# Splitting the sample chunks' expert value rows between the tensor and vector engines

A Trainium2 kernel in raw Bass, reviewed for correctness before it was run.

## The reference

~~~python
import jax, jax.numpy as jnp
from jax import lax
import numpy as np
D_MODEL = 1024
BATCH = 1
SEQ = 128
DEPTH = 1
DEC_BATCH = 1
DEC_SEQ = 512
PAST_LEN = 128
GRID_W = 64
N_HEADS = 8
KV_HEADS = 2
HEAD_DIM = 128
Q_GROUP = N_HEADS // KV_HEADS
ATTN_WIDTH = N_HEADS * HEAD_DIM
KV_WIDTH = KV_HEADS * HEAD_DIM
WINDOW = 128
BLOCK = 128
ROPE_BASE = 10000.0
ROPE_AXIS_FREQS = HEAD_DIM // 4
LRU_WIDTH = 1024
LRU_BLOCKS = 8
LRU_BLOCK_W = LRU_WIDTH // LRU_BLOCKS
LRU_C = 8.0
CONV_W = 4
CONV_PAD_LEFT = 2
PEER_HEADS = 8
N_KEYS = 128
N_EXPERTS = N_KEYS * N_KEYS
PK_DIM = 256
PK_HALF = PK_DIM // 2
PEER_TOPK = 16
PEER_CHUNK = 128
NORM_EPS = 1e-6
NEG_INF = -1e30
IN_COLS = ATTN_WIDTH + 2 * KV_WIDTH + 2 * LRU_WIDTH + 2 * D_MODEL
IN_SPLITS = (ATTN_WIDTH,
             ATTN_WIDTH + KV_WIDTH,
             ATTN_WIDTH + 2 * KV_WIDTH,
             ATTN_WIDTH + 2 * KV_WIDTH + LRU_WIDTH,
             ATTN_WIDTH + 2 * KV_WIDTH + 2 * LRU_WIDTH,
             ATTN_WIDTH + 2 * KV_WIDTH + 2 * LRU_WIDTH + D_MODEL)
kernel_name = "hybrid_diffusion_prefix_step"
def rmsnorm(x, g):
    xf = x.astype(jnp.float32)
    y = xf * lax.rsqrt(jnp.mean(xf * xf, axis=-1, keepdims=True) + NORM_EPS)
    return (y * g.astype(jnp.float32)).astype(x.dtype)
def adaln(cond, w_ada, b_ada):
    m = jax.nn.silu(cond) @ w_ada + b_ada
    return [t[:, None, :] for t in jnp.split(m, 6, axis=-1)]
def rope_2d(x):
    S = x.shape[1]
    rows = S // GRID_W
    row = jnp.repeat(jnp.arange(rows, dtype=jnp.float32), GRID_W)
    col = jnp.tile(jnp.arange(GRID_W, dtype=jnp.float32), rows)
    inv = ROPE_BASE ** (-jnp.arange(ROPE_AXIS_FREQS, dtype=jnp.float32) / ROPE_AXIS_FREQS)
    ang = jnp.concatenate([row[:, None] * inv, col[:, None] * inv], axis=-1)
    cos = jnp.cos(ang)[None, :, None, :].astype(x.dtype)
    sin = jnp.sin(ang)[None, :, None, :].astype(x.dtype)
    x1, x2 = jnp.split(x, 2, axis=-1)
    return jnp.concatenate([x1 * cos - x2 * sin, x1 * sin + x2 * cos], axis=-1)
def attend_block(q, k, v, mask, sink):
    s = jnp.einsum('bqkgd,bskd->bkgqs', q, k).astype(jnp.float32) * (HEAD_DIM ** -0.5)
    if mask is not None:
        s = jnp.where(mask, s, NEG_INF)
    sink_col = jnp.broadcast_to(sink.astype(jnp.float32).reshape(1, KV_HEADS, Q_GROUP, 1, 1),
                                s.shape[:-1] + (1,))
    p = jax.nn.softmax(jnp.concatenate([s, sink_col], axis=-1), axis=-1)[..., :-1]
    o = jnp.einsum('bkgqs,bskd->bqkgd', p.astype(v.dtype), v)
    return o.reshape(o.shape[0], o.shape[1], ATTN_WIDTH)
def context_attention(q, k, v, sink):
    B, S = q.shape[:2]
    nb = S // BLOCK
    qb = jnp.moveaxis(q.reshape(B, nb, BLOCK, KV_HEADS, Q_GROUP, HEAD_DIM), 1, 0)
    o = lax.map(lambda qi: attend_block(qi, k, v, None, sink), qb)
    return jnp.moveaxis(o, 0, 1).reshape(B, S, ATTN_WIDTH)
def latent_attention(q, k, v, k_ctx, v_ctx, sink):
    B, S = q.shape[:2]
    nb = S // BLOCK
    Sc = k_ctx.shape[1]
    def windows(t):
        tp = jnp.pad(t, ((0, 0), (BLOCK, BLOCK), (0, 0), (0, 0)))
        tp = tp.reshape(B, nb + 2, BLOCK, KV_HEADS, HEAD_DIM)
        w = jnp.concatenate([tp[:, :-2], tp[:, 1:-1], tp[:, 2:]], axis=2)
        return jnp.moveaxis(w, 1, 0)
    kw, vw = windows(k), windows(v)
    qb = jnp.moveaxis(q.reshape(B, nb, BLOCK, KV_HEADS, Q_GROUP, HEAD_DIM), 1, 0)
    qi_idx = jnp.arange(BLOCK)[:, None]
    kj_idx = jnp.arange(3 * BLOCK)[None, :]
    band = jnp.abs(qi_idx + BLOCK - kj_idx) <= WINDOW
    ctx_ok = jnp.ones((BLOCK, Sc), dtype=bool)
    def one(args):
        qi, ki, vi, n = args
        kpos = (n - 1) * BLOCK + kj_idx
        valid = band & (kpos >= 0) & (kpos < S)
        mask = jnp.concatenate([valid, ctx_ok], axis=-1)
        keys = jnp.concatenate([ki, k_ctx], axis=1)
        vals = jnp.concatenate([vi, v_ctx], axis=1)
        return attend_block(qi, keys, vals, mask, sink)
    o = lax.map(one, (qb, kw, vw, jnp.arange(nb)))
    return jnp.moveaxis(o, 0, 1).reshape(B, S, ATTN_WIDTH)
def dwconv(x, w, b):
    S = x.shape[1]
    xp = jnp.pad(x, ((0, 0), (CONV_PAD_LEFT, CONV_W - 1 - CONV_PAD_LEFT), (0, 0)))
    y = b
    for t in range(CONV_W):
        y = y + xp[:, t:t + S] * w[t]
    return y
def blockdiag(x, w):
    xs = x.reshape(x.shape[:-1] + (LRU_BLOCKS, LRU_BLOCK_W))
    return jnp.einsum('bsnd,nde->bsne', xs, w).reshape(x.shape)
def _lin_combine(left, right):
    a1, b1 = left
    a2, b2 = right
    return a1 * a2, a2 * b1 + b2
def rglru_dir(xc, w_a, b_a, w_i, b_i, lam, h0, reverse):
    xf = xc.astype(jnp.float32)
    if reverse:
        xf = jnp.flip(xf, axis=1)
    r = jax.nn.sigmoid(blockdiag(xf, w_a.astype(jnp.float32)) + b_a.astype(jnp.float32))
    ig = jax.nn.sigmoid(blockdiag(xf, w_i.astype(jnp.float32)) + b_i.astype(jnp.float32))
    log_a = -LRU_C * r * jax.nn.softplus(-lam.astype(jnp.float32))
    a = jnp.exp(log_a)
    bterm = jnp.sqrt(-jnp.expm1(2.0 * log_a)) * ig * xf
    bterm = bterm.at[:, 0].add(a[:, 0] * h0.astype(jnp.float32))
    _, h = lax.associative_scan(_lin_combine, (a, bterm), axis=1)
    final = h[:, -1]
    if reverse:
        h = jnp.flip(h, axis=1)
    return h.astype(xc.dtype), final.astype(xc.dtype)
def rglru_branch(xr, conv_w, conv_b, w_a, b_a, w_i, b_i, lam, h0_f, h0_b):
    xc = dwconv(xr, conv_w, conv_b)
    hf, hf_last = rglru_dir(xc, w_a[0], b_a[0], w_i[0], b_i[0], lam[0], h0_f, False)
    hb, hb_last = rglru_dir(xc, w_a[1], b_a[1], w_i[1], b_i[1], lam[1], h0_b, True)
    return hf + hb, hf_last, hb_last
def peer(h, w_q, sub_keys, u_tab, v_tab):
    shape = h.shape
    xt = h.reshape(-1, PEER_CHUNK, D_MODEL)
    def chunk(x):
        q = (x @ w_q).reshape(PEER_CHUNK, PEER_HEADS, 2, PK_HALF)
        s = jnp.einsum('chpd,hpnd->chpn', q, sub_keys).astype(jnp.float32)
        st, it = lax.top_k(s, PEER_TOPK)
        cand = (st[:, :, 0, :, None] + st[:, :, 1, None, :]).reshape(PEER_CHUNK, PEER_HEADS, -1)
        cidx = (it[:, :, 0, :, None] * N_KEYS + it[:, :, 1, None, :]).reshape(PEER_CHUNK, PEER_HEADS, -1)
        best, pos = lax.top_k(cand, PEER_TOPK)
        eidx = jnp.take_along_axis(cidx, pos, axis=-1)
        g = jax.nn.softmax(best, axis=-1)
        act = jax.nn.gelu(jnp.einsum('chkd,cd->chk', u_tab[eidx], x).astype(jnp.float32))
        return jnp.einsum('chk,chkd->cd', (g * act).astype(x.dtype), v_tab[eidx])
    return lax.map(chunk, xt).reshape(shape)
def trunk_layer(x, cond, p, cache):
    sh_a, sc_a, g_a, sh_f, sc_f, g_f = adaln(cond, p['w_ada'], p['b_ada'])
    B, S = x.shape[:2]
    h = rmsnorm(x, p['norm_attn_g']) * (1.0 + sc_a) + sh_a
    z = h @ p['w_in']
    q, k, v, xr, xg, ga, gr = jnp.split(z, IN_SPLITS, axis=-1)
    q = q.reshape(B, S, N_HEADS, HEAD_DIM)
    k = k.reshape(B, S, KV_HEADS, HEAD_DIM)
    v = v.reshape(B, S, KV_HEADS, HEAD_DIM)
    if cache is None:
        attn = context_attention(q, k, v, p['attn_sink'])
        h0_f = jnp.zeros((B, LRU_WIDTH), x.dtype)
        h0_b = jnp.zeros((B, LRU_WIDTH), x.dtype)
    else:
        k_ctx, v_ctx, h0_f, h0_b = cache
        attn = latent_attention(rope_2d(q), rope_2d(k), v, k_ctx, v_ctx, p['attn_sink'])
    rnn, hf_last, hb_last = rglru_branch(xr, p['conv_w'], p['conv_b'], p['lru_w_a'], p['lru_b_a'],
                                         p['lru_w_i'], p['lru_b_i'], p['lru_lambda'], h0_f, h0_b)
    a_out = attn @ p['w_attn_o']
    r_out = (rnn * jax.nn.gelu(xg)) @ p['w_rnn_o']
    mix = (jax.nn.sigmoid(ga) * a_out + jax.nn.sigmoid(gr) * r_out) @ p['w_out']
    x = x + g_a * mix
    h = rmsnorm(x, p['norm_ffn_g']) * (1.0 + sc_f) + sh_f
    x = x + g_f * peer(h, p['peer_w_q'], p['peer_keys'], p['peer_u'], p['peer_v'])
    return x, k, v, hf_last, hb_last
def setup_inputs(seed: int = 0) -> dict:
    key = jax.random.key(seed)
    ks = jax.random.split(key, 32)
    def nrm(k, shape, s):
        return s * jax.random.normal(k, shape, jnp.float32)
    u = jax.random.uniform(ks[20], (DEPTH, 2, LRU_WIDTH), jnp.float32, 0.9, 0.999)
    sig = u ** (1.0 / LRU_C)
    lru_lambda = jnp.log(sig) - jnp.log1p(-sig)
    return {
        "x_prompt": nrm(ks[0], (BATCH, SEQ, D_MODEL), 1.0),
        "x_sample": nrm(ks[1], (DEC_BATCH, DEC_SEQ, D_MODEL), 1.0),
        "c": nrm(ks[2], (DEC_BATCH, D_MODEL), 1.0),
        "cache_k": nrm(ks[3], (DEC_BATCH, DEPTH, PAST_LEN, KV_HEADS, HEAD_DIM), 1.0),
        "cache_v": nrm(ks[4], (DEC_BATCH, DEPTH, PAST_LEN, KV_HEADS, HEAD_DIM), 1.0),
        "state_h_fwd": nrm(ks[5], (DEC_BATCH, DEPTH, LRU_WIDTH), 0.5),
        "state_h_bwd": nrm(ks[6], (DEC_BATCH, DEPTH, LRU_WIDTH), 0.5),
        "c_ctx": nrm(ks[7], (D_MODEL,), 1.0),
        "norm_attn_g": 1.0 + nrm(ks[8], (DEPTH, D_MODEL), 0.05),
        "norm_ffn_g": 1.0 + nrm(ks[9], (DEPTH, D_MODEL), 0.05),
        "final_g": 1.0 + nrm(ks[10], (D_MODEL,), 0.05),
        "w_ada": nrm(ks[11], (DEPTH, D_MODEL, 6 * D_MODEL), D_MODEL ** -0.5),
        "b_ada": nrm(ks[12], (DEPTH, 6 * D_MODEL), 0.02),
        "w_in": nrm(ks[13], (DEPTH, D_MODEL, IN_COLS), D_MODEL ** -0.5),
        "attn_sink": nrm(ks[14], (DEPTH, N_HEADS), 0.5),
        "conv_w": nrm(ks[15], (DEPTH, CONV_W, LRU_WIDTH), CONV_W ** -0.5),
        "conv_b": nrm(ks[16], (DEPTH, LRU_WIDTH), 0.02),
        "lru_w_a": nrm(ks[17], (DEPTH, 2, LRU_BLOCKS, LRU_BLOCK_W, LRU_BLOCK_W), LRU_BLOCK_W ** -0.5),
        "lru_b_a": nrm(ks[18], (DEPTH, 2, LRU_WIDTH), 0.1),
        "lru_w_i": nrm(ks[19], (DEPTH, 2, LRU_BLOCKS, LRU_BLOCK_W, LRU_BLOCK_W), LRU_BLOCK_W ** -0.5),
        "lru_b_i": nrm(ks[21], (DEPTH, 2, LRU_WIDTH), 0.1),
        "lru_lambda": lru_lambda,
        "w_attn_o": nrm(ks[22], (DEPTH, ATTN_WIDTH, D_MODEL), ATTN_WIDTH ** -0.5),
        "w_rnn_o": nrm(ks[23], (DEPTH, LRU_WIDTH, D_MODEL), LRU_WIDTH ** -0.5),
        "w_out": nrm(ks[24], (DEPTH, D_MODEL, D_MODEL), D_MODEL ** -0.5),
        "peer_w_q": nrm(ks[25], (DEPTH, D_MODEL, PEER_HEADS * PK_DIM), D_MODEL ** -0.5),
        "peer_keys": nrm(ks[26], (DEPTH, PEER_HEADS, 2, N_KEYS, PK_HALF), PK_HALF ** -0.5),
        "peer_u": nrm(ks[27], (DEPTH, N_EXPERTS, D_MODEL), D_MODEL ** -0.5),
        "peer_v": nrm(ks[28], (DEPTH, N_EXPERTS, D_MODEL), 0.5),
    }
def reference(x_prompt, x_sample, c, cache_k, cache_v, state_h_fwd, state_h_bwd, c_ctx,
              norm_attn_g, norm_ffn_g, final_g, w_ada, b_ada, w_in, attn_sink, conv_w, conv_b,
              lru_w_a, lru_b_a, lru_w_i, lru_b_i, lru_lambda, w_attn_o, w_rnn_o, w_out,
              peer_w_q, peer_keys, peer_u, peer_v):
    xp, xs = x_prompt, x_sample
    ks_out, vs_out, hf_out, hb_out = [], [], [], []
    for l in range(DEPTH):
        p = {
            'norm_attn_g': norm_attn_g[l], 'norm_ffn_g': norm_ffn_g[l],
            'w_ada': w_ada[l], 'b_ada': b_ada[l], 'w_in': w_in[l], 'attn_sink': attn_sink[l],
            'conv_w': conv_w[l], 'conv_b': conv_b[l],
            'lru_w_a': lru_w_a[l], 'lru_b_a': lru_b_a[l], 'lru_w_i': lru_w_i[l], 'lru_b_i': lru_b_i[l],
            'lru_lambda': lru_lambda[l], 'w_attn_o': w_attn_o[l], 'w_rnn_o': w_rnn_o[l], 'w_out': w_out[l],
            'peer_w_q': peer_w_q[l], 'peer_keys': peer_keys[l], 'peer_u': peer_u[l], 'peer_v': peer_v[l],
        }
        xp, k_l, v_l, hf_l, hb_l = trunk_layer(xp, c_ctx[None, :], p, None)
        ks_out.append(k_l)
        vs_out.append(v_l)
        hf_out.append(hf_l)
        hb_out.append(hb_l)
        xs, _, _, _, _ = trunk_layer(xs, c, p, (cache_k[:, l], cache_v[:, l],
                                                state_h_fwd[:, l], state_h_bwd[:, l]))
    y_prompt = rmsnorm(xp, final_g)
    y_sample = rmsnorm(xs, final_g)
    new_cache_k = jnp.stack(ks_out, axis=1)
    new_cache_v = jnp.stack(vs_out, axis=1)
    new_state_h_fwd = jnp.stack(hf_out, axis=1)
    new_state_h_bwd = jnp.stack(hb_out, axis=1)
    return (y_prompt, y_sample, new_cache_k, new_cache_v, new_state_h_fwd, new_state_h_bwd)
_drawn_inputs = setup_inputs
def setup_inputs(seed=0):
    import zlib
    import numpy as np
    out = dict(_drawn_inputs(seed))
    spreads = {}
    factors = {'cache_k': 3.556, 'cache_v': 3.646, 'attn_sink': 8.0, 'lru_b_a': 3.989}
    for name, (base, spread) in spreads.items():
        noise = np.random.default_rng([zlib.crc32(name.encode()), seed]).standard_normal(out[name].shape)
        drawn = base * np.exp(spread * noise) if base else spread * noise
        out[name] = __import__('jax').numpy.asarray(drawn.astype(out[name].dtype))
    for name, factor in factors.items():
        out[name] = (out[name] * factor).astype(out[name].dtype)
    return out
~~~

## The kernel before

This version passed the check below.

Parts that the change does not touch are left out, as marked.

~~~python
from contextlib import ExitStack
import concourse.bass as bass
from concourse import mybir
ALU = mybir.AluOpType
ACT = mybir.ActivationFunctionType
AX_X = mybir.AxisListType.X
F32 = mybir.dt.float32
U32 = mybir.dt.uint32
P = 128
GELU_C = 0.044715
GELU_S = 0.7978845608028654
NEG_BIG = -3.0e38
class Chain:
    def __init__(self, eng, sem):
        self.eng, self.sem, self.n = eng, sem, 0
    def mark(self, ins):
        self.n += 1
        ins.then_inc(self.sem, 1)
        return self.n
    def wait(self, n=None):
        self.eng.wait_ge(self.sem, self.n if n is None else n)
    def link(self, ins):
        self.mark(ins)
        self.wait()
def hybrid_step(nc, ins, outs, ada_scratch):
    y_prompt, y_sample, new_k, new_v, new_hf, new_hb = outs
    D = ins["w_in"].shape[1]
    KD = D // P
    HD = ins["cache_k"].shape[-1]
    NKV = ins["cache_k"].shape[-2]
    NH = ins["attn_sink"].shape[-1]
    G = NH // NKV
    KVW = NKV * HD
    LB = ins["lru_w_a"].shape[2]
    HP = ins["peer_keys"].shape[1] * 2
    PH = HP // 2
    NKEY = ins["peer_keys"].shape[3]
    TOPK = 16
    SLOTS = PH * TOPK
    EPS = 1e-6
    SCALE = float(HD) ** -0.5
    TC = 256
    C_Q, C_K, C_V = 0, NH * HD, NH * HD + KVW
    C_XR = C_V + KVW
    C_XG, C_GA = C_XR + D, C_XR + 2 * D
    C_GR = C_GA + D
    assert KVW == TC
    assert HD == P and NKEY == P and SLOTS == P and LB == KD
    TOK = [ins["x_prompt"].shape[1], ins["x_sample"].shape[1]]
    NT = [n // P for n in TOK]
    CH0 = [0, NT[0]]
    NCH = sum(NT)
    PHASES = (0, 1)
    CTX = TOK[1]
# ... lines 55 to 61 left out
    AHEAD = 4
# ... lines 63 to 68 left out
    NADA = ins["w_ada"].shape[2] // TC
# ... lines 70 to 80 left out
    for ph in PHASES:
# ... lines 82 to 141 left out
        for hp in range(HP):
            unit((ph, "pq", hp), 4 + hp % 2)
            if hp:
                unit((ph, "sc", hp - 1), (hp - 1) % 2)
                if ph == 0 and hp in ada_after:
                    unit(("ada", ada_after[hp]), 2)
        unit((ph, "sc", HP - 1), (HP - 1) % 2)
        if ph == 0:
            unit(("state",), 7)
    WR = 4
    tiles, last_unit = [], {}
    def tile(key, unit_key):
        tiles.append(key)
        last_unit[key] = unit_key
    tile(("keys",), ("keys", HP // 4 - 1))
    for n in ada_first:
        tile(("ada", n), ("ada", n))
    for ph in PHASES:
# ... lines 160 to 184 left out
        for i in range(0, HP, 2):
            tile((ph, "pq", i), (ph, "pq", i + 1))
            for hp in (i, i + 1):
                if ph == 0 and hp in ada_after:
                    tile(("ada", ada_after[hp]), ("ada", ada_after[hp]))
    slot = {key: i % WR for i, key in enumerate(tiles)}
    fill = {key: i // WR + 1 for i, key in enumerate(tiles)}
    def tile_source(key):
        if key == ("keys",):
            return ins["peer_keys"][0].rearrange("h t n d -> n (h t) d")
        if key[0] == "ada":
            w, c = ins["w_ada"][0], key[1] * TC
        else:
            ph, what, i = (*key, 0)[:3]
            w_in = ins["w_in"][0]
            w, c = {
                "xr": (w_in, C_XR + i * P), "xg": (w_in, C_XG + i * P),
                "gr": (w_in, C_GR + i * P), "ga": (w_in, C_GA + i * P),
                "k": (w_in, C_K), "v": (w_in, C_V), "q": (w_in, C_Q + i * P),
                "ro": (ins["w_rnn_o"][0], i * P), "ao": (ins["w_attn_o"][0], i * P),
                "out": (ins["w_out"][0], i * TC), "pq": (ins["peer_w_q"][0], i * P),
            }[what]
        return w.rearrange("(k p) n -> p k n", p=P)[:, :, c:c + TC]
    RING = 16
    C1 = CH0[1]
    steps = [[("u", C1)]] + [[("u", c + 1), ("v", c)] for c in range(C1, NCH - 1)] + [[("v", NCH - 1)]]
    PARTS = 4
    DIAGS = 4
    SOFT_AT = 72
    turns = [(*step[n % len(step)], n // len(step)) for step in steps for n in range(len(step) * SLOTS)]
    taken = {"u": 0, "v": 0}
    count_after = []
    for table, _, _ in turns:
        taken[table] += 1
        count_after.append(taken[table])
    RING0 = 5
    assert NT[0] == 1
    with ExitStack() as ctx:
        def sb(name, shape, dt=F32):
            return ctx.enter_context(nc.sbuf_tensor(name, shape, dt))
        def sem(name):
            return ctx.enter_context(nc.semaphore(name))
        N1 = TOK[1]
        TILE = KD * TC
        big = sb("big", [P, WR * TILE + 2 * KD * N1])
        w_tile = [big[:, s * TILE:(s + 1) * TILE].rearrange("p (k n) -> p k n", k=KD) for s in range(WR)]
        keys_tile = big[:, slot[("keys",)] * TILE:(slot[("keys",)] + 1) * TILE].rearrange("p (i d) -> p i d", i=HP)
        o_h = WR * TILE
        hT = big[:, o_h:o_h + KD * N1].rearrange("p (k n) -> p k n", k=KD)
        featT = big[:, o_h + KD * N1:o_h + 2 * KD * N1].rearrange("p (k n) -> p k n", k=KD)
        assert RING * D <= WR * TILE + 2 * KD * N1
        ring = [big[:, r * D:(r + 1) * D] for r in range(RING)]
        mix_region = sb("mix_region", [P, KD * N1])
        mixT = mix_region[:, :].rearrange("p (k n) -> p k n", k=KD)
        lru_w = mix_region[:, :].rearrange("p (w n e) -> p w n e", w=4, n=LB)
        top_v = mix_region[:, 0:4 * HP * TOPK].rearrange("p (t h k) -> p t h k", t=4, h=HP)
        top_i = mix_region[:, 4 * HP * TOPK:8 * HP * TOPK].bitcast(U32).rearrange("p (t h k) -> p t h k", t=4, h=HP)
        acc = [mix_region[:, (2 + i) * D:(3 + i) * D] for i in range(2)]
        assert 8 * HP * TOPK <= 2 * D
        work = sb("work", [P, 12 * N1])
# ... lines 245 to 255 left out
        pq_sb = [wk(0), wk(1)]
        diag = work[:, 0:DIAGS * P].rearrange("p (i n) -> p i n", i=DIAGS)
        cut = wk(2)
        cand = wk(4, 4)
        hot = wk(8, 4)
        b_ada = work[0:2, 0:NADA * TC]
        ada_sb = big[0:2, o_h:o_h + NADA * TC]
        assert NADA * TC <= 12 * N1 and NADA * TC <= 2 * KD * N1
        x_all = sb("x_all", [P, NCH, D])
        h2_all = sb("h2_all", [P, NCH, D])
        ada_late = {2: h2_all[0:2, C1 + 1:C1 + 3, :], 5: h2_all[0:2, C1:C1 + 1, :]}
        kT = sb("kT", [P, NKV, N1 + P])
        v_sb = sb("v_sb", [P, NT[1] + 1, KVW])
# ... lines 269 to 278 left out
        mod_a = sb("mod_a", [P, 2, KD])
        gf_row = sb("gf_row", [P, 2, D])
        final_row = sb("final_row", [P, D])
        sink = sb("sink", [P, NH])
# ... lines 283 to 291 left out
        state_out = sb("state_out", [2 * LB, P])
        eidx = sb("eidx", [P, NCH, SLOTS], U32)
        gw = sb("gw", [P, NCH, SLOTS])
        iota16 = sb("iota16", [P, TOPK])
        best = sb("best", [P, 3, SLOTS])
        pos = sb("pos", [P, 3, SLOTS], U32)
        sel = sb("sel", [P, 4, SLOTS])
        it_f = sb("it_f", [P, HP, TOPK])
        sred = sb("sred", [P, 2, PH])
        dots = sb("dots", [P, SLOTS])
        gel = sb("gel", [P, SLOTS])
        ring0_more = sb("ring0_more", [P, 2, D])
        ring0 = [h2_all[:, c, :] for c in range(C1 + 1, NCH)] + [ring0_more[:, i, :] for i in range(2)]
        assert len(ring0) == RING0
        acc0 = [gf_row[:, 1, :], final_row[:, :]]
        psum = [ctx.enter_context(nc.psum_tensor(f"bank{b}", [P, 512], F32)) for b in range(8)]
        def ps(key):
            return psum[bank[key]]
        bank_full = [sem(f"bank_full{b}") for b in range(8)]
        bank_free = [sem(f"bank_free{b}") for b in range(8)]
# ... lines 312 to 318 left out
            sem, ("vcols_ready", "silu_half", "silu_ready", "ada_ready"))
        lam_abs, lam_exp = sem("lam_abs"), sem("lam_exp")
        var_ready, std_ready, xn_ready = map(sem, ("var_ready", "std_ready", "xn_ready"))
        xc_ready, sq_ready, cub_ready, gtanh_ready = map(sem, ("xc_ready", "sq_ready", "cub_ready", "gtanh_ready"))
        e2_ready, w_ready, root_ready = map(sem, ("e2_ready", "w_ready", "root_ready"))
        lru_done = sem("lru_done")
        rg_ready, mix_ready = sem("rg_ready"), sem("mix_ready")
        v_ready = sem("v_ready")
        neg_ready, prob_ready, o_part, o_ready, attn_ready = map(
            sem, ("neg_ready", "prob_ready", "o_part", "o_ready", "attn_ready"))
        pT_ready = [sem("pT_even_ready"), sem("pT_odd_ready")]
        pq_ready = sem("pq_ready")
        state_ready, state_turned = sem("state_ready"), sem("state_turned")
        soft_ready, route_ready = sem("soft_ready"), sem("route_ready")
        bestdiff = sem("bestdiff")
        row_in = [sem(f"row_in{r}") for r in range(RING)]
        row0_in = [sem(f"row0_in{r}") for r in range(RING0)]
        slot0_used, sums0_done = sem("slot0_used"), sem("sums0_done")
        row_used = {"u": sem("u_row_used"), "v": sem("v_row_used")}
        gw_ready, diag_ready = sem("gw_ready"), sem("diag_ready")
        sums_full, sums_free = sem("sums_full"), sem("sums_free")
        dots_ready, gsq_ready, gcub_ready, gt_ready = map(sem, ("dots_ready", "gsq_ready", "gcub_ready", "gt_ready"))
        fvar_ready, fstd_ready, y_ready = sem("fvar_ready"), sem("fstd_ready"), sem("y_ready")
        saved = sem("saved")
        block = ctx.enter_context(nc.Block())
        V_C, V_G, V_LAM, V_BA, V_BI, V_CW, V_CB, V_SF = 0, 16, 24, 40, 56, 72, 104, 112
        def var1(ph, t):
            return t if ph == 0 else 2 * NT[0] + t
        def var2(ph, t):
            return NT[0] + t if ph == 0 else 2 * NT[0] + NT[1] + t
        o_units = [(ph, "o", q) for ph in PHASES for q in quads(ph)]
        ot_units = [(ph, "ot", q) for ph in PHASES for q in quads(ph)]
        def values_done(eng, Q, h):
            if h >= 2:
                eng.wait_ge(o_part, (G - 1) * Q + h - 1)
            elif Q:
                eng.wait_ge(bank_full[bank[o_units[Q - 1]]], use[o_units[Q - 1]])
        @block.sync
        def _(sp_):
# ... lines 358 to 371 left out
            def load_tile(key):
                i = tiles.index(key)
                if i >= WR:
                    u = last_unit[tiles[i - WR]]
                    sp_.wait_ge(bank_full[bank[u]], use[u])
                dst = keys_tile if key == ("keys",) else w_tile[slot[key]]
                sp_.dma_start(dst, tile_source(key)).then_inc(tile_full[slot[key]], 16)
            load_tile(("keys",))
# ... lines 380 to 389 left out
            sp_.dma_start(ada_late[5], ins["b_ada"][0:1, 5 * D:6 * D].partition_broadcast(2)).then_inc(bada_in, 16)
            sp_.dma_start(x_all[:, 0:NT[0], :], ins["x_prompt"][0].rearrange("(t p) d -> p t d", p=P)).then_inc(x_in, 16)
            sp_.dma_start(x_all[:, NT[0]:NCH, :], ins["x_sample"][0].rearrange("(t p) d -> p t d", p=P)).then_inc(x_in, 16)
            def load_lru():
                for w, name in enumerate(("lru_w_a", "lru_w_i")):
# ... lines 395 to 406 left out
            load_tile((0, "xr", 0))
            sp_.wait_ge(ada_ready, len(ada_first))
            sp_.dma_start(ada_scratch[:, 4 * D:5 * D], ada_sb[:, 4 * D:5 * D]).then_inc(ada_saved, 16)
            sp_.wait_ge(ada_saved, 32)
            for ph in PHASES:
                lo = tiles.index((0, "xr", 0)) + 1 if ph == 0 else tiles.index((1, "xr", 0))
                hi = tiles.index((1, "xr", 0)) if ph == 0 else len(tiles)
                for key in tiles[lo:hi]:
                    if key == (1, "xr", 4):
                        sp_.wait_ge(route_ready, CH0[ph])
                        load_lru()
                        sp_.wait_ge(ada_ready, NADA)
                        sp_.dma_start(ada_scratch[:, 5 * D:6 * D], h2_all[0:2, C1, :]).then_inc(ada_saved, 16)
                        sp_.wait_ge(ada_saved, 64)
                        sp_.dma_start(gf_row[:, 0, :], ada_scratch[0, 5 * D:6 * D].partition_broadcast(P)).then_inc(final_in, 16)
                    if key == (0, "ro", 2):
                        sp_.wait_ge(ada_ready, len(ada_first) + len(ada_lru))
                        sp_.dma_start(ada_scratch[:, 2 * D:4 * D].rearrange("p (c n) -> p c n", c=2), ada_late[2])\
                            .then_inc(ada_saved, 16)
# ... lines 426 to 438 left out
            sp_.wait_ge(sums0_done, 1)
            sp_.dma_start(gf_row[:, 1, :], ada_scratch[1, 5 * D:6 * D].partition_broadcast(P)).then_inc(final_in, 16)
            sp_.dma_start(final_row[:, :], ins["final_g"].partition_broadcast(P)).then_inc(final_in, 16)
            sp_.wait_ge(state_turned, 1)
            sp_.dma_start(new_hf[0, 0].rearrange("(r x) -> r x", x=P), state_out[0:LB, :]).then_inc(saved, 16)
            sp_.dma_start(new_hb[0, 0].rearrange("(r x) -> r x", x=P), state_out[LB:2 * LB, :]).then_inc(saved, 16)
            for c in range(NCH):
                dst = y_prompt[0, c * P:(c + 1) * P, :] if c < NT[0] else y_sample[0, (c - NT[0]) * P:(c - NT[0] + 1) * P, :]
                sp_.wait_ge(y_ready, c + 1)
                sp_.dma_start(dst, x_all[:, c, :]).then_inc(saved, 16)
            sp_.wait_ge(saved, 16 * (4 + NCH))
        @block.tensor
        def _(pe):
# ... lines 452 to 501 left out
            for ph in PHASES:
                N = TOK[ph]
# ... lines 504 to 594 left out
                def turn_values(i):
                    q = qs[i]
                    Q = NKV * CH0[ph] + i
# ... lines 598 to 604 left out
                for i, q in enumerate(qs):
                    n, kv = q
                    Q = NKV * CH0[ph] + i
# ... lines 608 to 611 left out
                    o = open_unit((ph, "o", q))
                    if i == len(qs) - 1:
                        merge_gate("ga", 0)
                    def values(h):
                        pe.wait_ge(pT_ready[h % 2], G // 2 * Q + h // 2 + 1)
                        for i_, b in enumerate(blocks):
                            last = nc.tensor.matmul(o[:, h * P:(h + 1) * P], pT[h % 2][:, i_ * P:(i_ + 1) * P],
                                                    v_sb[:, b, kv * P:(kv + 1) * P],
                                                    start=(i_ == 0), stop=(i_ == len(blocks) - 1))
                        if h == G - 1:
                            close_unit((ph, "o", q), last)
                        else:
                            last.then_inc(o_part, 1)
                    for h in range(G):
                        pe.wait_ge(prob_ready, G * Q + h + 1)
                        key = (ph, "pt", q, h)
                        u = open_unit(key)
                        for i_ in range(len(blocks)):
                            last = nc.tensor.transpose(u[:, i_ * P:(i_ + 1) * P],
                                                       sm_pair[Q % 2][:, h, i_ * P:(i_ + 1) * P], ident[:, :])
                        close_unit(key, last)
# ... lines 633 to 637 left out
                merge_gate("ga", 1)
                turn_values(len(qs) - 1)
                stage_left()
                for m in range(2, AHEAD):
# ... lines 642 to 646 left out
                def turn_h2(t):
                    pe.wait_ge(xn_ready, var2(ph, t) + 1)
                    for i in range(2):
                        u = open_unit((ph, "h2", t, i))
                        for k in range(4):
                            f = (4 * i + k) * P
                            last = nc.tensor.transpose(u[:, k * P:(k + 1) * P], h2_all[:, CH0[ph] + t, f:f + P], ident[:, :])
                        close_unit((ph, "h2", t, i), last)
                for t in range(NT[ph]):
                    for n in range(D // TC):
# ... lines 657 to 659 left out
                        for k in range(KD):
                            last = nc.tensor.matmul(u[:, 0:TC], mixT[:, k, t * P:(t + 1) * P], w[:, k, :],
                                                    start=(k == 0), stop=(k == KD - 1))
                        close_unit(key, last)
# ... lines 664 to 669 left out
                def scores(hp):
                    pe.wait_ge(pq_ready, HP * ph + hp + 1)
                    u = open_unit((ph, "sc", hp))
                    for t in range(NT[ph]):
                        last = nc.tensor.matmul(u[:, t * P:(t + 1) * P], pq_sb[hp % 2][:, t * P:(t + 1) * P],
                                                keysT[:, hp, :], start=True, stop=True)
                    close_unit((ph, "sc", hp), last)
                for hp in range(HP):
                    w = arrived((ph, "pq", hp - hp % 2))
                    feature_unit((ph, "pq", hp), w, (hp % 2) * P, featT)
                    if hp:
                        scores(hp - 1)
                        if ph == 0 and hp in ada_after:
                            adaln(ada_after[hp])
                scores(HP - 1)
                if ph == 0:
                    pe.wait_ge(state_ready, 2 * LB)
                    u = open_unit(("state",))
                    close_unit(("state",), nc.tensor.transpose(u[0:2 * LB, 0:P], state[:, :], ident[:, :]))
                end_stage()
            for turn, (table, c, k) in enumerate(turns):
                if table != "v":
                    continue
                r, n = turn % RING, count_after[turn]
                if k == 0 and c - C1 >= 2:
                    pe.wait_ge(sums_free, c - C1 - 1)
                pe.wait_ge(diag_ready, n)
                pe.wait_ge(row_in[r], 16 * (turn // RING + 1))
                for i in range(2):
                    last = nc.tensor.matmul(psum[2 * (c % 2) + i][:, :], diag[:, (n - 1) % DIAGS, :],
                                            ring[r][:, i * 512:(i + 1) * 512], start=(k == 0), stop=(k == SLOTS - 1))
                last.then_inc(row_used["v"], 1)
                if k == SLOTS - 1:
                    pe.drain().then_inc(sums_full, 1)
        @block.scalar
        def _(act):
            chain = Chain(act, act_chain)
            stage = [0]
            def full(key):
                act.wait_ge(bank_full[bank[key]], use[key])
                return ps(key)
            def end_stage():
                stage[0] += 1
                act.drain().then_inc(act_stage, 1)
                act.wait_ge(pe_stage, stage[0])
                act.wait_ge(dve_stage, stage[0])
            def run(out, in_, func, **kw):
                return nc.scalar.activation(out, in_, func, **kw)
            u = full(("vcols",))
            chain.link(run(vcols[:, :], u[:, 0:P], ACT.Identity))
            act.drain().then_inc(vcols_ready, 1)
# ... lines 721 to 723 left out
            u = full(("kctx",))
            chain.mark(run(kT[:, :, CTX:CTX + P], u[:, 0:KVW].rearrange("p (h s) -> p h s", h=NKV), ACT.Identity))
            chain.wait()
            act.drain().then_inc(bank_free[bank[("kctx",)]], 1)
# ... lines 728 to 732 left out
            def gelu_dots(c):
                act.wait_ge(dots_ready, c + 1)
                run(gel[:, :], dots[:, :], ACT.Square).then_inc(gsq_ready, 1)
                act.wait_ge(gcub_ready, c + 1)
                run(gel[:, :], gel[:, :], ACT.Tanh, scale=GELU_C * GELU_S).then_inc(gt_ready, 1)
# ... lines 738 to 740 left out
            for ph in PHASES:
                N = TOK[ph]
# ... lines 743 to 764 left out
                for j in range(LB):
                    B = LB * ph + j
                    if j + 1 < LB:
                        gelu_in(j + 1)
                    i = j + 1 - (LB - NKV)
                    if ph and 0 <= i < NKV:
                        u = full((ph, "v", i))
                        run(v_sb[:, 2 * i:2 * i + 2, :], u[:, :].rearrange("p (t n) -> p t n", t=2), ACT.Identity)\
# ... lines 773 to 815 left out
                def width(n):
                    return P if ph == 0 else (min(n + 1, NT[ph] - 1) - max(n - 1, 0) + 2) * P
                def exps(i):
                    Q = NKV * CH0[ph] + i
                    W = width(qs[i][0])
# ... lines 821 to 828 left out
                for i, q in enumerate(qs):
                    n, kv = q
                    Q = NKV * CH0[ph] + i
                    W = width(n)
                    for h in range(G):
# ... lines 834 to 837 left out
                        act.drain().then_inc(bank_free[bank[(ph, "pt", q, h)]], 1)
                    if i + 1 < len(qs):
                        exps(i + 1)
                    for j in ([i - 1] if i else []) + ([i] if i == len(qs) - 1 else []):
                        q = qs[j]
                        u = full((ph, "ot", q))
# ... lines 844 to 848 left out
                for t in range(NT[ph] + 1):
                    if t < NT[ph]:
                        v = var2(ph, t)
                        act.wait_ge(var_ready, v + 1)
                        run(nrm[:, v, 2:3], nrm[:, v, 1:2], ACT.Sqrt).then_inc(std_ready, 1)
                    for i in range(2 if t else 0):
                        u = full((ph, "h2", t - 1, i))
                        run(featT[:, 4 * i:4 * i + 4, (t - 1) * P:t * P], u[:, :].rearrange("p (k s) -> p k s", k=4),
                            ACT.Identity).then_inc(bank_free[bank[(ph, "h2", t - 1, i)]], 1)
                if ph == 0:
                    norm1(1)
                end_stage()
                for hp in range(HP):
                    u = full((ph, "pq", hp))
                    if hp >= 2:
                        s = (ph, "sc", hp - 2)
                        act.wait_ge(bank_full[bank[s]], use[s])
                    chain.link(run(pq_sb[hp % 2][:, 0:N], u[:, 0:N], ACT.Identity))
                    act.drain().then_inc(bank_free[bank[(ph, "pq", hp)]], 1)
                    act.drain().then_inc(pq_ready, 1)
                end_stage()
                if ph == 0:
                    soft(0)
            def diags(c, k0, k1):
                for k in range(k0, k1):
                    n = (c - C1) * SLOTS + k
                    if n >= DIAGS:
                        act.wait_ge(row_used["v"], n - DIAGS + 1)
                    run(diag[:, n % DIAGS, :], ident[:, :], ACT.Identity, scale=gw[:, c, k:k + 1]).then_inc(diag_ready, 1)
            soft(C1)
            for step in steps:
                v_chunk = [c for table, c in step if table == "v"]
                u_chunk = [c for table, c in step if table == "u"]
                for c in v_chunk:
                    act.wait_ge(gw_ready, c - C1 + 1)
                    diags(c, 0, SOFT_AT)
                if u_chunk and u_chunk[0] + 1 < NCH:
                    soft(u_chunk[0] + 1)
                for c in v_chunk:
                    diags(c, SOFT_AT, SLOTS)
                for c in u_chunk:
                    gelu_dots(c)
                if step is steps[0]:
                    final(0)
                for c in v_chunk:
                    final(c)
        @block.vector
        def _(dve):
            V = nc.vector
            chain = Chain(dve, dve_chain)
            link, mark = chain.link, chain.mark
            stage = [0]
            def full(key):
# ... lines 902 to 945 left out
            for i in range(HP // 4):
                u = full(("keys", i))
                mark(V.tensor_copy(keysT[:, 4 * i:4 * i + 4, :], u[:, :].rearrange("p (i n) -> p i n", i=4)))
                free(("keys", i))
            dve.wait_ge(bada_in, 48)
            def add_bias(n):
                u = full(("ada", n))
                c = n * TC
                if n in ada_first:
                    out, bias = ada_sb[:, c:c + TC], b_ada[:, c:c + TC]
                else:
                    at, c = (C1, n - 5 * per_c) if n in ada_topk else (C1 + 1 + (n // per_c - 2), n % per_c)
                    out = bias = h2_all[0:2, at, c * TC:(c + 1) * TC]
# ... lines 959 to 972 left out
            def serve(n):
                for _ in range(n):
# ... lines 975 to 979 left out
                    if s_ < SLOTS:
                        V.tensor_tensor_reduce(ring0[r], ring0[r], h2_all[:, 0, :], 1.0, 0.0, ALU.mult, ALU.add,
                                               dots[:, s_:s_ + 1]).then_inc(slot0_used, 1)
                    else:
                        a_, w_ = acc0[s_ % 2], gw[:, 0, s_ - SLOTS:s_ - SLOTS + 1]
                        if s_ < SLOTS + 2:
                            V.tensor_scalar(a_, ring0[r], w_, None, ALU.mult).then_inc(slot0_used, 1)
                        else:
                            dve.wait_ge(slot0_used, RING0 + s_ - 1)
                            V.scalar_tensor_tensor(a_, ring0[r], w_, a_, ALU.mult, ALU.add).then_inc(slot0_used, 1)
                    served[0] += 1
            def gelu_dots(c):
                if c == 0:
                    serve(SLOTS)
                    dve.wait_ge(slot0_used, RING0 + SLOTS)
                    gelu0[0] = True
                dve.drain().then_inc(dots_ready, 1)
# ... lines 997 to 1001 left out
                link(V.scalar_tensor_tensor(gw[:, c, :], gw[:, c, :], 0.5, gel[:, :], ALU.mult, ALU.mult))
            def add_sums(c, acc_):
                x = x_all[:, c, :]
                link(V.tensor_tensor(acc_[0], acc_[0], acc_[1], ALU.add))
# ... lines 1006 to 1033 left out
            def experts(c, h0, h1):
                nh = h1 - h0
                S = slice(h0 * TOPK, h1 * TOPK)
# ... lines 1037 to 1070 left out
            for ph in PHASES:
                N = TOK[ph]
# ... lines 1073 to 1094 left out
                def conv(j):
                    B = LB * ph + j
# ... lines 1097 to 1121 left out
                for j in range(LB):
                    B = LB * ph + j
# ... lines 1124 to 1180 left out
                def soft(q):
                    n = q[0]
                    kv = q[1]
                    Q = NKV * CH0[ph] + quads(ph).index(q)
                    W = P if ph == 0 else (min(n + 1, NT[ph] - 1) - max(n - 1, 0) + 2) * P
# ... lines 1186 to 1203 left out
                for i, q in enumerate(qs):
                    Q = NKV * CH0[ph] + i
                    n = q[0]
                    if i + 1 < len(qs):
                        soft(qs[i + 1])
                    serve(4)
# ... lines 1210 to 1227 left out
                for t in range(NT[ph]):
                    c = CH0[ph] + t
                    for n in range(D // TC):
                        u = full((ph, "mix", n, t))
                        x = x_all[:, c, n * TC:(n + 1) * TC]
                        link(V.scalar_tensor_tensor(mix_tmp[:, 0:TC], u[:, 0:TC], 0.5, gate_row[:, n * TC:(n + 1) * TC],
                                                    ALU.mult, ALU.mult))
                        free((ph, "mix", n, t))
                        link(V.tensor_tensor(x, x, mix_tmp[:, 0:TC], ALU.add))
                        serve(2)
                    if ph and t == 1:
                        serve(2 * SLOTS)
                        dve.wait_ge(slot0_used, RING0 + 2 * SLOTS)
                        dve.wait_ge(final_in, 16)
                        add_sums(0, acc0)
                        dve.drain().then_inc(sums0_done, 1)
                    v = var2(ph, t)
                    variance(v, x_all[:, c, :], h2_all[:, c, :])
                    dve.drain().then_inc(var_ready, 1)
                    dve.wait_ge(std_ready, v + 1)
                    r = inverse_root(v)
                    link(V.scalar_tensor_tensor(h2_all[:, c, :], x_all[:, c, :], r, scale_row, ALU.mult, ALU.mult))
                    V.tensor_tensor(h2_all[:, c, :], h2_all[:, c, :], shift_row, ALU.add).then_inc(xn_ready, 1)
                if ph == 0:
                    norm1(1)
                end_stage()
                for hp in range(HP):
                    u = full((ph, "sc", hp))
                    for t in range(NT[ph]):
# ... lines 1257 to 1259 left out
                        link(V.max(tv[:, 0:8], s))
                        mark(V.max_index(ti[:, 0:8], tv[:, 0:8], s))
                        link(V.match_replace(cu, tv[:, 0:8], s, NEG_BIG))
                        link(V.max(tv[:, 8:16], cu))
                        link(V.max_index(ti[:, 8:16], tv[:, 8:16], cu))
                    free((ph, "sc", hp))
                    if ph == 0 and hp + 1 in ada_after:
                        add_bias(ada_after[hp + 1])
                    if hp % 2:
                        best_sums(CH0[ph], hp // 2)
                        if hp == HP - 1:
                            best_diffs(CH0[ph])
                        experts(CH0[ph], hp // 2, hp // 2 + 1)
                if ph == 0:
                    u = full(("state",))
                    link(V.tensor_copy(state_out[:, :], u[0:2 * LB, 0:P]))
                    free(("state",))
                    dve.drain().then_inc(state_turned, 1)
                end_stage()
                if ph == 0:
                    routed(0)
                    dve.drain().then_inc(slot0_used, RING0)
                    served[0] = 0
            def add_peer(c):
                x = x_all[:, c, :]
                dve.wait_ge(sums_full, c - C1 + 1)
                for i in range(2):
                    mark(V.tensor_tensor(acc[0][:, i * 512:(i + 1) * 512], psum[2 * (c % 2) + i][:, :],
                                         gf_row[:, 1, i * 512:(i + 1) * 512], ALU.mult))
                chain.wait()
                dve.drain().then_inc(sums_free, 1)
                link(V.tensor_tensor(x, x, acc[0], ALU.add))
            routed(C1)
            turn = 0
            for step in steps:
                rows = len(step) * SLOTS
                for n in range(rows):
                    table, c, k = turns[turn]
                    if step[0][0] == "u" and n % (rows // PARTS) == 0 and step[0][1] + 1 < NCH:
                        route(step[0][1] + 1, n // (rows // PARTS))
                    if table == "u":
                        r = turn % RING
                        dve.wait_ge(row_in[r], 16 * (turn // RING + 1))
                        V.tensor_tensor_reduce(ring[r], ring[r], h2_all[:, c, :], 1.0, 0.0, ALU.mult, ALU.add,
                                               dots[:, k:k + 1]).then_inc(row_used["u"], 1)
                    turn += 1
                for table, c in step:
                    if table == "u":
                        dve.wait_ge(row_used["u"], (c - C1 + 1) * SLOTS)
                        gelu_dots(c)
                        dve.drain().then_inc(gw_ready, 1)
                if step is steps[0]:
                    dve.wait_ge(final_in, 48)
                    final(0, ring0_more[:, 0, :])
                for table, c in step:
                    if table == "v":
                        add_peer(c)
                        final(c, acc[1])
        @block.gpsimd
        def _(pool):
            g = nc.gpsimd
            def fetch(table, c, k, dst, landed):
                g.indirect_dma_start(dst, None, ins["peer_" + table][0],
                                     bass.IndirectOffsetOnAxis(ap=eidx[:, c, k:k + 1], axis=0)).then_inc(landed, 16)
            pool.wait_ge(route_ready, 1)
            for n in range(2 * SLOTS):
                r = n % RING0
                pool.wait_ge(slot0_used, n + 1)
                fetch("u" if n < SLOTS else "v", 0, n % SLOTS, ring0[r], row0_in[r])
            for turn, (table, c, k) in enumerate(turns):
                r = turn % RING
                if k == 0:
                    pool.wait_ge(route_ready, c + 1)
                if turn >= RING:
                    before = turns[turn - RING][0]
                    pool.wait_ge(row_used[before], count_after[turn - RING])
                fetch(table, c, k, ring[r], row_in[r])
_INS = ['x_prompt', 'x_sample', 'c', 'cache_k', 'cache_v', 'state_h_fwd', 'state_h_bwd', 'c_ctx', 'norm_attn_g',
        'norm_ffn_g', 'final_g', 'w_ada', 'b_ada', 'w_in', 'attn_sink', 'conv_w', 'conv_b', 'lru_w_a', 'lru_b_a',
        'lru_w_i', 'lru_b_i', 'lru_lambda', 'w_attn_o', 'w_rnn_o', 'w_out', 'peer_w_q', 'peer_keys', 'peer_u',
        'peer_v']
_OUTS = [((1, 128, 1024), 'float32'), ((1, 512, 1024), 'float32'), ((1, 1, 128, 2, 128), 'float32'),
         ((1, 1, 128, 2, 128), 'float32'), ((1, 1, 1024), 'float32'), ((1, 1, 1024), 'float32')]
def _constants(np, tokens, head_dim, block, grid_w, topk):
    freqs = head_dim // 4
    rows = tokens // grid_w
    row = np.repeat(np.arange(rows, dtype=np.float32), grid_w)
    col = np.tile(np.arange(grid_w, dtype=np.float32), rows)
    inv = (np.float32(10000.0) ** (-np.arange(freqs, dtype=np.float32) / np.float32(freqs))).astype(np.float32)
    ang = np.concatenate([row[:, None] * inv, col[:, None] * inv], axis=-1).T
    cos, sin = np.cos(ang).astype(np.float32), np.sin(ang).astype(np.float32)
    q, k = np.arange(block)[:, None], np.arange(block)[None, :]
    before = np.where(k >= q, 0.0, -1e30).astype(np.float32)
    after = np.where(k <= q, 0.0, -1e30).astype(np.float32)
    none = np.zeros_like(before)
    return {
        "rope_cos": np.concatenate([cos, cos]), "rope_sin": np.concatenate([sin, -sin]),
        "mask": np.concatenate([before, none, after, none, before, none, none], axis=1),
        "ident": np.eye(block, dtype=np.float32),
        "iota16": np.broadcast_to(np.arange(topk, dtype=np.float32), (block, topk)).copy(),
    }
def kernel(**inputs):
# ... lines 1362 to 1369 left out
    for name, a in given.items():
        arrays[f"in_{name}_dram"] = a
        ins[name] = nc.dram_tensor(f"in_{name}_dram", a.shape, _mybir.dt.from_np(a.dtype), kind="ExternalInput").ap()
    for i, (shape, dtype) in enumerate(_OUTS):
        dt = _mybir.dt.from_np(_np.dtype(dtype))
        outs.append(nc.dram_tensor(f"out_{i}_dram", shape, dt, kind="ExternalOutput").ap())
    scratch = nc.dram_tensor("ada_scratch", (2, 6144), _mybir.dt.float32, kind="Internal").ap()
    hybrid_step(nc, ins, outs, scratch)
    r = _run(nc, [arrays], core_ids=[0])
    return tuple(r.results[0][f"out_{i}_dram"] for i in range(len(_OUTS)))
~~~

## The change

The weighted sum of gathered `peer_v` rows for the sample chunks used to run wholly on the tensor engine, as diagonal matmuls accumulated in PSUM. This version gives even slots to the tensor engine and odd slots to the vector engine, which folds them into two alternating SBUF accumulators, `acc[0]` and `acc[1]`. That halves the number of diagonals the scalar engine builds and the number of matmuls. `add_peer` then joins the PSUM half with the SBUF halves and calls `add_sums`. Ring reuse is now counted by consuming engine, through `by` and `row_used`, instead of by table.

~~~diff
--- before.py
+++ after.py
@@ -211,13 +211,14 @@
     PARTS = 4
     DIAGS = 4
     SOFT_AT = 72
     turns = [(*step[n % len(step)], n // len(step)) for step in steps for n in range(len(step) * SLOTS)]
-    taken = {"u": 0, "v": 0}
-    count_after = []
-    for table, _, _ in turns:
-        taken[table] += 1
-        count_after.append(taken[table])
+    taken = {"vector": 0, "tensor": 0}
+    by, count_after = [], []
+    for table, _, k in turns:
+        by.append("tensor" if table == "v" and k % 2 == 0 else "vector")
+        taken[by[-1]] += 1
+        count_after.append(taken[by[-1]])
     RING0 = 5
     assert NT[0] == 1
     with ExitStack() as ctx:
         def sb(name, shape, dt=F32):
@@ -333,9 +334,9 @@
         bestdiff = sem("bestdiff")
         row_in = [sem(f"row_in{r}") for r in range(RING)]
         row0_in = [sem(f"row0_in{r}") for r in range(RING0)]
         slot0_used, sums0_done = sem("slot0_used"), sem("sums0_done")
-        row_used = {"u": sem("u_row_used"), "v": sem("v_row_used")}
+        row_used = {"vector": sem("vector_row_used"), "tensor": sem("tensor_row_used")}
         gw_ready, diag_ready = sem("gw_ready"), sem("diag_ready")
         sums_full, sums_free = sem("sums_full"), sem("sums_free")
         dots_ready, gsq_ready, gcub_ready, gt_ready = map(sem, ("dots_ready", "gsq_ready", "gcub_ready", "gt_ready"))
         fvar_ready, fstd_ready, y_ready = sem("fvar_ready"), sem("fstd_ready"), sem("y_ready")
@@ -687,20 +688,20 @@
                     u = open_unit(("state",))
                     close_unit(("state",), nc.tensor.transpose(u[0:2 * LB, 0:P], state[:, :], ident[:, :]))
                 end_stage()
             for turn, (table, c, k) in enumerate(turns):
-                if table != "v":
+                if by[turn] != "tensor":
                     continue
                 r, n = turn % RING, count_after[turn]
                 if k == 0 and c - C1 >= 2:
                     pe.wait_ge(sums_free, c - C1 - 1)
                 pe.wait_ge(diag_ready, n)
                 pe.wait_ge(row_in[r], 16 * (turn // RING + 1))
                 for i in range(2):
                     last = nc.tensor.matmul(psum[2 * (c % 2) + i][:, :], diag[:, (n - 1) % DIAGS, :],
-                                            ring[r][:, i * 512:(i + 1) * 512], start=(k == 0), stop=(k == SLOTS - 1))
-                last.then_inc(row_used["v"], 1)
-                if k == SLOTS - 1:
+                                            ring[r][:, i * 512:(i + 1) * 512], start=(k == 0), stop=(k == SLOTS - 2))
+                last.then_inc(row_used["tensor"], 1)
+                if k == SLOTS - 2:
                     pe.drain().then_inc(sums_full, 1)
         @block.scalar
         def _(act):
             chain = Chain(act, act_chain)
@@ -869,12 +870,12 @@
                 end_stage()
                 if ph == 0:
                     soft(0)
             def diags(c, k0, k1):
-                for k in range(k0, k1):
-                    n = (c - C1) * SLOTS + k
+                for k in range(k0, k1, 2):
+                    n = ((c - C1) * SLOTS + k) // 2
                     if n >= DIAGS:
-                        act.wait_ge(row_used["v"], n - DIAGS + 1)
+                        act.wait_ge(row_used["tensor"], n - DIAGS + 1)
                     run(diag[:, n % DIAGS, :], ident[:, :], ACT.Identity, scale=gw[:, c, k:k + 1]).then_inc(diag_ready, 1)
             soft(C1)
             for step in steps:
                 v_chunk = [c for table, c in step if table == "v"]
@@ -1280,33 +1281,42 @@
                     routed(0)
                     dve.drain().then_inc(slot0_used, RING0)
                     served[0] = 0
             def add_peer(c):
-                x = x_all[:, c, :]
                 dve.wait_ge(sums_full, c - C1 + 1)
                 for i in range(2):
-                    mark(V.tensor_tensor(acc[0][:, i * 512:(i + 1) * 512], psum[2 * (c % 2) + i][:, :],
-                                         gf_row[:, 1, i * 512:(i + 1) * 512], ALU.mult))
+                    link(V.tensor_tensor(acc[0][:, i * 512:(i + 1) * 512], psum[2 * (c % 2) + i][:, :],
+                                         acc[0][:, i * 512:(i + 1) * 512], ALU.add))
                 chain.wait()
                 dve.drain().then_inc(sums_free, 1)
-                link(V.tensor_tensor(x, x, acc[0], ALU.add))
+                add_sums(c, acc)
             routed(C1)
             turn = 0
             for step in steps:
                 rows = len(step) * SLOTS
+                if step[-1][0] == "v":
+                    for a_ in acc:
+                        link(V.memset(a_, 0.0))
                 for n in range(rows):
                     table, c, k = turns[turn]
                     if step[0][0] == "u" and n % (rows // PARTS) == 0 and step[0][1] + 1 < NCH:
                         route(step[0][1] + 1, n // (rows // PARTS))
                     if table == "u":
                         r = turn % RING
                         dve.wait_ge(row_in[r], 16 * (turn // RING + 1))
                         V.tensor_tensor_reduce(ring[r], ring[r], h2_all[:, c, :], 1.0, 0.0, ALU.mult, ALU.add,
-                                               dots[:, k:k + 1]).then_inc(row_used["u"], 1)
+                                               dots[:, k:k + 1]).then_inc(row_used["vector"], 1)
+                    elif by[turn] == "vector":
+                        r, a_ = turn % RING, acc[k // 2 % 2]
+                        if k >= 4:
+                            dve.wait_ge(row_used["vector"], count_after[turn - 4 * len(step)])
+                        dve.wait_ge(row_in[r], 16 * (turn // RING + 1))
+                        V.scalar_tensor_tensor(a_, ring[r], gw[:, c, k:k + 1], a_, ALU.mult, ALU.add)\
+                            .then_inc(row_used["vector"], 1)
                     turn += 1
                 for table, c in step:
                     if table == "u":
-                        dve.wait_ge(row_used["u"], (c - C1 + 1) * SLOTS)
+                        dve.wait_ge(row_used["vector"], count_after[turn - len(step)])
                         gelu_dots(c)
                         dve.drain().then_inc(gw_ready, 1)
                 if step is steps[0]:
                     dve.wait_ge(final_in, 48)
@@ -1330,10 +1340,9 @@
                 r = turn % RING
                 if k == 0:
                     pool.wait_ge(route_ready, c + 1)
                 if turn >= RING:
-                    before = turns[turn - RING][0]
-                    pool.wait_ge(row_used[before], count_after[turn - RING])
+                    pool.wait_ge(row_used[by[turn - RING]], count_after[turn - RING])
                 fetch(table, c, k, ring[r], row_in[r])
 _INS = ['x_prompt', 'x_sample', 'c', 'cache_k', 'cache_v', 'state_h_fwd', 'state_h_bwd', 'c_ctx', 'norm_attn_g',
         'norm_ffn_g', 'final_g', 'w_ada', 'b_ada', 'w_in', 'attn_sink', 'conv_w', 'conv_b', 'lru_w_a', 'lru_b_a',
         'lru_w_i', 'lru_b_i', 'lru_lambda', 'w_attn_o', 'w_rnn_o', 'w_out', 'peer_w_q', 'peer_keys', 'peer_u',
~~~

## The check

The check is the build for the chip, then a run in the instruction-level simulator with its race detector on. The run must end, and the outputs must be finite and agree with the reference within bounds. The ways it can end:

A. it passes
B. a data race: two accesses to the same memory (SBUF, PSUM or DRAM) that nothing orders, a PSUM bank conflict among them
C. a semaphore race: a wait that different increments can meet, or an increment or clear that is not ordered with a wait and can change what the wait sees
D. deadlock or hang: instructions wait on each other for ever, whether the build finds the cycle, the simulator stops, or the run times out
E. NaN or inf turns up in an output or on the way
F. wrong values: finite, but they differ from the reference by more than the check allows
G. a read of memory that was never written or still holds another tile's data, or an access out of bounds
H. the build refuses the kernel: no space, an operand or instruction that the hardware rules do not allow, or a check of the builder such as low-precision accumulation
I. the chip stops the program with an error

## The review, before the run

Sizes: C1 = 1, NCH = 5, SLOTS = 128, RING = 16, DIAGS = 4. The steps are [u1], [u2,v1], [u3,v2], [u4,v3], [v4].

**Ring slots.** Pool waits on `row_used[by[turn - RING]]` up to `count_after[turn - RING]`. Each semaphore has one incrementing engine, and that engine walks `turns` in order. The vector engine increments for every u and every odd v; the tensor engine increments for every even v. The `row_in[r]` waits are unchanged. Safe.

**Diagonals.** The scalar engine uses n = ((c-C1)*128+k)//2 for even k, and SOFT_AT = 72 is even, so n runs without gaps. The tensor engine uses slot `(n - 1) % DIAGS` with its 1-based count, which is the same slot. The wait for n-DIAGS+1 uses is right.

**PSUM.** `start` is at k = 0 and `stop` at k = 126, the last even slot. `sums_full` is raised once per chunk. Banks alternate with c%2, and `sums_free` still guards reuse two chunks later. `add_peer` takes one PSUM operand and one SBUF operand. Safe.

**Deadlock.** While the scalar engine sits in `soft`, the tensor engine is stuck at v72, which is turn 145 of the step. Pool can therefore fetch through turn 160, the same limit as before. The vector engine's new odd rows arrive in turn order and add no cycle. Safe.

**Accumulator set-up.** `acc` occupies columns 2D to 4D of `mix_region`, clear of `top_v` and `top_i`. Both memsets are linked. Slots k = 1 and k = 3 start from zero. Each later slot waits for the previous write of its own accumulator through `count_after[turn - 4 * len(step)]`. The scalar operand `gw[:, c, k:k+1]` was finished, with a link, one step earlier. Safe.

**Hidden code.** `add_sums` must choose the gate row by chunk. It takes c and the accumulator pair as arguments, so this is likely, but the line is not shown.

**Accumulator hand-off.** This place deserves the least trust. The final accumulations are k = 125 into `acc[0]` and k = 127 into `acc[1]`. At k = 127 the vector engine waits only for k = 123.

- In a u+v step, `count_after[turn - len(step)]` is the count of u127, which covers v125 but not v127. `gelu_dots` then issues `dve.drain().then_inc(dots_ready, 1)`, and the scalar engine's answer comes back before the vector engine goes on. That covers v127.
- The last step is [v4] alone. The `if table == "u"` block never runs, so there is neither a `row_used` wait nor a drain. `add_peer(4)` begins with `dve.wait_ge(sums_full, c - C1 + 1)`.

That wait proves only that the tensor engine finished k = 126. The tensor engine's gates reach back to the fetch of turn k = 126. Pool issued that fetch after vector row k = 109 at the latest. Nothing in that path depends on k = 125.

The first `V.tensor_tensor` of `add_peer` then reads and overwrites `acc[0][:, 0:512]` while k = 125's `scalar_tensor_tensor` has no ordered completion. `link` waits after the instruction it marks, so it cannot protect that instruction's own read. The read of `acc[1]` in `add_sums` has no direct wait on k = 127 either.

Both accesses are on the vector engine, but program order is not a fence. The Trainium skill's VectorE page says the pipeline flush does not make a same-engine read-after-write safe and that a semaphore is needed. It also reports that one intervening vector op removed the stale read in its measurement, so silicon might give the right numbers here.

The kernel itself treats the wait as mandatory. Prompt rows wait for the accumulation two back. The prompt's `add_sums(0, acc0)` is preceded by `dve.wait_ge(slot0_used, RING0 + 2 * SLOTS)`. No counterpart exists for `acc` in the last step. A race detector should report an unordered write and read of `acc[0]`.

Numerics: fp32 throughout, and only the summation order changes.

Chances: A 0.20, B 0.69, C 0.02, D 0.02, E 0.01, F 0.04, G 0.01, H 0.01, I 0.00.

Forecast: B.

## The result

The version failed with a data race.

~~~text
RaceCondition: Single-core race (core 0)
READ(mix_region) without proper synchronization with prior op WRITE(mix_region) which is DVE instruction #3300, but this READ is only synchronized with DVE instructions through #3299.
Prior Instruction I-12302 : DVE TensorScalarPtr wait:S[row_in13]>=1024 out=[dt.float32@mix_region_set+2048:[[4096, 128], [1, 1024]]] in=[dt.float32@big_set+13312:[[16384, 128], [1, 1024]], dt.float32@gw_set+637:[[640, 128], [1, 1]], dt.float32@mix_region_set+2048:[[4096, 128], [1, 1024]]] op0=AluOpType.mult reverse0=False op1=AluOpType.add reverse1=False apply_transpose=False is_tensor_scalar_addr=False is_scalar_tensor_tensor=True is_tensor_tensor_scan=False negate_second_output=False  update:S[vector_row_used]++1
Current Instruction I-12307 : DVE TensorTensor wait:S[sums_full]>=4 out=[dt.float32@mix_region_set+2048:[[4096, 128], [1, 512]]] in=[dt.float32@bank0_set:[[512, 128], [1, 512]], dt.float32@mix_region_set+2048:[[4096, 128], [1, 512]]] op=AluOpType.add  update:S[dve_chain]++1
~~~

## The repair

A later version passed the same check. Against the failing version:

~~~diff
--- before.py
+++ after.py
@@ -212,18 +212,19 @@
     DIAGS = 4
     SOFT_AT = 72
     turns = [(*step[n % len(step)], n // len(step)) for step in steps for n in range(len(step) * SLOTS)]
     taken = {"vector": 0, "tensor": 0}
     by, count_after = [], []
     for table, _, k in turns:
         by.append("tensor" if table == "v" and k % 2 == 0 else "vector")
         taken[by[-1]] += 1
         count_after.append(taken[by[-1]])
+    sums_at = {c: n for (table, c, k), n in zip(turns, count_after) if table == "v" and k == SLOTS - 1}
     RING0 = 5
     assert NT[0] == 1
     with ExitStack() as ctx:
         def sb(name, shape, dt=F32):
             return ctx.enter_context(nc.sbuf_tensor(name, shape, dt))
         def sem(name):
             return ctx.enter_context(nc.semaphore(name))
         N1 = TOK[1]
         TILE = KD * TC
@@ -1276,18 +1277,19 @@
                     link(V.tensor_copy(state_out[:, :], u[0:2 * LB, 0:P]))
                     free(("state",))
                     dve.drain().then_inc(state_turned, 1)
                 end_stage()
                 if ph == 0:
                     routed(0)
                     dve.drain().then_inc(slot0_used, RING0)
                     served[0] = 0
             def add_peer(c):
+                dve.wait_ge(row_used["vector"], sums_at[c])
                 dve.wait_ge(sums_full, c - C1 + 1)
                 for i in range(2):
                     link(V.tensor_tensor(acc[0][:, i * 512:(i + 1) * 512], psum[2 * (c % 2) + i][:, :],
                                          acc[0][:, i * 512:(i + 1) * 512], ALU.add))
                 chain.wait()
                 dve.drain().then_inc(sums_free, 1)
                 add_sums(c, acc)
             routed(C1)
             turn = 0
~~~

## Which parts matter

Each of these was run through the same check:

- only the part of the repair at lines 221 to 221 (from `RING0 = 5`) of the failing version: failed with a data race, as before

## Why

The fault is in the last step, where `add_peer(4)` reads `acc[0]` with no wait on the vector row that last wrote it.

**Decoding the message.** The prior instruction writes `mix_region_set+2048`, which is `acc[0]`, since `acc` starts at column 2 × 1024. Its scalar is `gw_set+637` = 4 × 128 + 125, so c = 4 and k = 125. Its wait `S[row_in13]>=1024` is 16 × 64, which gives turn 63 × 16 + 13 = 1021. There are 128 + 3 × 256 + 128 = 1024 turns, so turn 1021 lies in step `[("v", 4)]`. The current instruction waits `S[sums_full]>=4` and reads `bank0`. That is the first `V.tensor_tensor` of `add_peer(4)`.

**The counts.** After the three u+v steps the vector engine has counted 128 + 3 × 192 = 704 rows. In the last step, row k brings `row_used["vector"]` to 704 + (k + 1) / 2: 766 for k = 123, 767 for k = 125 and 768 for k = 127.

At k = 127 the guard `dve.wait_ge(row_used["vector"], count_after[turn - 4 * len(step)])` looks four turns back, to turn 1019. It therefore waits for 766, that is k = 123. No wait for 767 or 768 follows. The message's "only synchronized with DVE instructions through #3299" fits this: #3300 is k = 125, and the last vector row waited for is the one before it.

**Why nothing else covers it.** The block under `if table == "u":` holds both a `row_used["vector"]` wait and the drains of `gelu_dots` and `gw_ready`. The last step has no u table, so the block is skipped.

The remaining wait, on `sums_full`, reports the tensor engine's even rows. The fetches behind those rows depend on vector rows no later than k = 109. `link` marks the `tensor_tensor` and waits after it, so it cannot order that instruction's own read.

In the u+v steps, the wait on `count_after[turn - len(step)]` reaches row u127, which comes after v125. The drains and the exchange with the scalar engine then come before `add_peer`. The race printed is for c = 4. Whether chunks 1 to 3 need anything more is not settled by the message alone.

The version before the change had no such dependence: `add_peer` only wrote `acc[0]` before reading it back, and no vector row accumulated there.

**The repair.** The line that cures the fault is `dve.wait_ge(row_used["vector"], sums_at[c])` at the head of `add_peer`. `sums_at[c]` is the vector count at k = 127 of chunk c: 320, 512, 704 and 768 for c = 1 to 4. Waiting for 768 means that both k = 125 and k = 127 have completed, so both accumulators are final before they are read. It is a wait on the producing instructions' own completion increments, so it orders the accesses and does not merely silence the check.

The `sums_at` dictionary only supplies the number. With that part alone the run failed as before. The wait alone was not run; it needs `sums_at` to exist. Nothing in the repair is unrelated.

**Not settled.** No run shows whether a wait placed only in the last step would pass. No run shows whether the failing version's numbers would have been right.

## On a chip

Possibly, but nothing shown settles it. The Trainium skill's VectorE page says the pipeline flush does not make a same-engine read-after-write safe and reports stale reads with no semaphore between two consecutive ops; it also says one intervening vector op removed them. Here row k = 127 stands between the write of `acc[0]` and its read, so the chip may give right values by timing, with no ordering in the code to guarantee it.

## The review in hindsight

The review was right, and named both the place and the letter. The deciding step was to take the last step separately: "The `if table == "u"` block never runs, so there is neither a `row_used` wait nor a drain." It had already noted that "At k = 127 the vector engine waits only for k = 123", and it closed the remaining route by showing that `sums_full` and Pool's fetches reach back only to k = 109. The message names exactly k = 125 of chunk 4 and the first `tensor_tensor` of `add_peer`.

The review also added that "The read of `acc[1]` in `add_sums` has no direct wait on k = 127 either." That is true as worded. However, `add_peer` first links two `tensor_tensor` instructions issued after k = 127 on the same engine. The message counts coverage as "through #3299", a position in the vector engine's order, so those links probably cover k = 127. The one race printed is on `acc[0]`, and it does not settle the read of `acc[1]`.

## What to carry to other kernels

When an accumulation that rotates over several buffers moves to a new engine, check the hand-off as well as the loop: a wait on the write before last of the same buffer leaves the final write to each buffer uncovered. Trace the first and last trips separately, since a wait or drain that covers the hand-off in middle trips may sit in a branch that they skip. A semaphore raised by another engine's half of the work need not cover the last writes of this engine's half, and on the vector engine program order is not a completion fence.
